# A change to a kernel

A Trainium2 kernel in raw Bass. Each change is traced through the code before it is run; then its result is given, and at the end why.

## The inputs

From the reference program:

~~~python
D_MODEL = 1024
BATCH = 1
SEQ = 2048
DEPTH = 1
CHUNK = 64
ROPE_THETA = 10000.0
EPS = 1e-6
NEG_INF = -1e30
ATT_HEAD_DIM = 64
ATT_WIDTH = D_MODEL // 2
ATT_HEADS = ATT_WIDTH // ATT_HEAD_DIM
ATT_KV_HEADS = ATT_HEADS // 4
ATT_GROUP = ATT_HEADS // ATT_KV_HEADS
KV_WIDTH = ATT_KV_HEADS * ATT_HEAD_DIM
WINDOW = 128
WINDOW_CHUNKS = WINDOW // CHUNK
WIN_KEYS = WINDOW_CHUNKS * CHUNK
HGRN_WIDTH = D_MODEL - ATT_WIDTH
HGRN_EXPAND = 128
HGRN_HEADS = HGRN_WIDTH // HGRN_EXPAND
HGRN_HEAD_K = HGRN_EXPAND
HGRN_HEAD_V = HGRN_WIDTH // HGRN_HEADS
D_MIX = ATT_WIDTH + HGRN_WIDTH
_IN_SIZES = (ATT_WIDTH, KV_WIDTH, KV_WIDTH, ATT_WIDTH,
             HGRN_WIDTH, HGRN_WIDTH, HGRN_WIDTH, HGRN_WIDTH)
P_IN = int(sum(_IN_SIZES))
SPLIT_POINTS = tuple(int(v) for v in np.cumsum(_IN_SIZES)[:-1])
kernel_name = "hybrid_swa_sink_hgrn2_block"
_drawn_inputs = setup_inputs
def setup_inputs(seed: int = 0) -> dict:
    key = jax.random.key(seed)
    ks = jax.random.split(key, 8)
    x = jax.random.normal(ks[0], (BATCH, SEQ, D_MODEL), jnp.float32)
    w_norm_pre = 1.0 + 0.01 * jax.random.normal(ks[1], (DEPTH, D_MODEL), jnp.float32)
    w_in = jax.random.normal(ks[2], (DEPTH, D_MODEL, P_IN), jnp.float32) * D_MODEL ** -0.5
    attn_sinks = 0.5 * jax.random.normal(ks[3], (DEPTH, ATT_HEADS), jnp.float32)
    hgrn_lb = 0.1 * jax.random.normal(ks[4], (DEPTH + 1, HGRN_WIDTH), jnp.float32)
    hgrn_norm = 1.0 + 0.01 * jax.random.normal(ks[5], (DEPTH, HGRN_HEAD_V), jnp.float32)
    w_out = jax.random.normal(ks[6], (DEPTH, D_MIX, D_MODEL), jnp.float32) * D_MIX ** -0.5
    w_norm_post = 1.0 + 0.01 * jax.random.normal(ks[7], (DEPTH, D_MODEL), jnp.float32)
    return {"x": x, "w_norm_pre": w_norm_pre, "w_in": w_in, "attn_sinks": attn_sinks,
            "hgrn_lb": hgrn_lb, "hgrn_norm": hgrn_norm, "w_out": w_out,
            "w_norm_post": w_norm_post}
def setup_inputs(seed=0):
    import zlib
    import numpy as np
    out = dict(_drawn_inputs(seed))
    spreads = {}
    factors = {'w_norm_pre': 3.397, 'attn_sinks': 64.0, 'hgrn_norm': 37.797, 'w_norm_post': 46.243}
    for name, (base, spread) in spreads.items():
        noise = np.random.default_rng([zlib.crc32(name.encode()), seed]).standard_normal(out[name].shape)
        drawn = base * np.exp(spread * noise) if base else spread * noise
        out[name] = __import__('jax').numpy.asarray(drawn.astype(out[name].dtype))
    for name, factor in factors.items():
        out[name] = (out[name] * factor).astype(out[name].dtype)
    return out
~~~

## The kernel

This version passes the check below. Parts that the changes do not touch are left out, as marked.

~~~python
import math
from contextlib import ExitStack
import numpy as np
import concourse.bass as bass
from concourse import mybir
FP32 = mybir.dt.float32
FP32R = mybir.dt.float32r
INT32 = mybir.dt.int32
ALU = mybir.AluOpType
ACT = mybir.ActivationFunctionType
AX = mybir.AxisListType
P = 128
SEQ, D_MODEL = 2048, 1024
N = 512
TILES = SEQ // N
KT = D_MODEL // P
CHUNK = 64
CHUNKS = N // CHUNK
PAIRS = N // P
HEADS = 4
QT = 4
# ... lines 22 to 25 left out
K_TILE, V_TILE = 0, 1
Q0, Z0 = 2, 2 + QT
H0 = Z0 + QT
OUT0 = H0 + 4 * HEADS
WT = OUT0 + KT
ROPE_TILES = [K_TILE] + [Q0 + j for j in range(QT)]
RAW_SLOTS = 4
RAW_SLOT = [w % RAW_SLOTS for w in range(WT)]
SPLIT_SLOT = [s for r in (4, 4, 4, 4, 4, 4, 4, 3, 3) for s in range(r)]
RAW_USES = [RAW_SLOT.count(s) for s in range(RAW_SLOTS)]
assert len(SPLIT_SLOT) == WT and OUT0 == 26
SCORES0 = Z0 + 3
# ... lines 38 to 45 stand in the diff
    return H0 + 4 * h + 1
def value(h):
    return H0 + 4 * h + 2
def gate(h):
    return H0 + 4 * h + 3
# ... lines 51 to 54 left out
FIRST_SPLIT = 2
# ... lines 56 to 58 left out
        self.sem, self.per_tile = sem, per_tile
    def start(self, engine):
        engine.sem_inc(self.sem, self.per_tile)
    def after(self, tile, i):
        assert -self.per_tile <= i < self.per_tile
        return tile * self.per_tile + (self.per_tile + i + 1)
def hybrid_block(nc, x, x_rows, weights, cos, sin, vectors, w_post, squares, out):
    ctx = ExitStack()
    with ctx:
        def sb(name, shape, dt=FP32):
            return ctx.enter_context(nc.sbuf_tensor(name, [P] + shape, dt))
        def sem(name):
            return ctx.enter_context(nc.semaphore(name))
        x_in = sb("x_in", [KT, N])
        h_hi, h_lo = sb("h_hi", [KT, N], FP32R), sb("h_lo", [KT, N], FP32R)
# ... lines 74 to 76 left out
        q_gate = sb("q_gate", [2 * QT, N])
        queries = q_gate[:, 0:QT, :].rearrange("p q n -> p (q n)").rearrange(
            "p (h c j n) -> p h c j n", h=2, c=CHUNKS, j=2)
        k_t = sb("k_t", [2, CHUNK + N])
# ... lines 81 to 87 stand in the diff
        v_r, z_r, h_mix = sb("v_r", [N]), sb("z_r", [N]), sb("h_mix", [N])
        probs = sb("probs", [2, 4, P])
        probs_t = sb("probs_t", [N])
        v_tok = sb("v_tok", [P])
        kv_tok = sb("kv_tok", [2, P])
        a_t = sb("a_t", [P])
# ... lines 94 to 100 stand in the diff
        ident = sq_in[:, 0, :]
        causal = sq_in[:, 1, :].bitcast(INT32)
        first_mask = sb("first_mask", [P])
        w_post_t = sb("w_post_t", [2, N])
        vec = sb("vec", [KT + 1 + 2 * HEADS + 4])
        w_pre, w_head = vec[:, 0:KT], vec[:, KT:KT + 1]
# ... lines 107 to 117 left out
        eps = sb("eps", [1])
        bank = [ctx.enter_context(nc.psum_tensor(f"bank{i}", [P, N], FP32)) for i in range(8)]
        score_b, probs_b, att_b, tok_b, pair_b = bank[3:]
        def acc(w):
            return bank[w % 3]
        y_bank = (score_b, bank[2], bank[0], bank[1]), (probs_b, att_b, tok_b, pair_b)
        x_first = [sem(f"x_first{k}") for k in range(0, KT, 2)]
# ... lines 125 to 128 left out
        stored = [sem(f"stored{i}") for i in range(2)]
        def count(name, per_tile):
            return Count(sem(name), per_tile)
        tile_done = count("tile_done", WT - 2)
        x_summed, y_done = count("x_summed", 1), count("y_done", 8)
# ... lines 134 to 137 left out
        gate_ln, gate_sig = (count(n, QT + HEADS) for n in ("gate_ln", "gate_sig"))
        f_ln, f_sig, f_log, f_exp, f_end = (count(n, HEADS) for n in ("f_ln", "f_sig", "f_log", "f_exp", "f_end"))
# ... lines 140 to 142 left out
        x_squared, h_hi_done = count("x_squared", KT), count("h_hi_done", KT)
        y_squared, x_rstd, y_rstd = count("y_squared", 8), count("x_rstd", 1), count("y_rstd", 4)
        act_step = count("act_step", 2 * (QT + HEADS) + 2 * HEADS + 3 * HEADS * PAIRS + 1 + 4)
        tile_read = count("tile_read", OUT0)
        roped = count("roped", len(ROPE_TILES))
        gate_arg = count("gate_arg", QT + HEADS)
        f_gate, f_scan, f_rel = (count(n, HEADS) for n in ("f_gate", "f_scan", "f_rel"))
# ... lines 150 to 167 stand in the diff
            engine.wait_ge(*loaded(w_loaded[RAW_SLOT[w]], RAW_USES[RAW_SLOT[w]], tile, w // RAW_SLOTS))
        def chunk(c, n=1):
            return slice(c * CHUNK, (c + n) * CHUNK)
# ... lines 171 to 180 left out
            return slice(p * P, (p + 1) * P)
        block = ctx.enter_context(nc.Block())
        @block.sync
# ... lines 184 to 189 stand in the diff
            def load_weights(tile, w):
                sp.wait_ge(lo_split.sem, lo_split.after(tile, before(w, RAW_SLOT)))
                sp.dma_start(w_raw[:, RAW_SLOT[w], :, :],
                             weights[w * P:(w + 1) * P, :].rearrange("p (k m) -> p k m", k=KT)).then_inc(w_loaded[RAW_SLOT[w]], 16)
            def load_residual(t, half):
                k = half * KT // 2
# ... lines 196 to 207 stand in the diff
                    if w == H0:
                        load_x(t + 1, (t + 1) % TILES)
                    if w == WT - 3:
                        load_residual(t, 0)
# ... lines 212 to 227 stand in the diff
                k, part = m // 3, m % 3
                s = SPLIT_SLOT[w]
                stationary, moving = ((w_hi, h_hi), (w_lo, h_hi), (w_hi, h_lo))[part]
                mm = pe.matmul(acc(w)[:, :], stationary[:, s, k, :], moving[:, k, :],
                               start=(m == 0), stop=(m == 3 * KT - 1), skip_group_check=True)
                if last:
                    mm.then_inc(tile_done.sem, 1)
            def out_product(half, k, b, part):
                w = OUT0 + 4 * half + k // 2
                mix, weight = ((mix_hi, w_hi), (mix_lo, w_hi), (mix_hi, w_lo))[part]
                mm = pe.matmul(y_bank[half][b][:, :], mix[:, k, b * P:(b + 1) * P],
# ... lines 239 to 243 left out
            def scores(t, c):
# ... lines 245 to 249 left out
                for b in range(4):
                    g, hp = b // 2, b % 2
                    mm = pe.matmul(score_b[:, pair(b)], queries[:, hp, c, :, :].rearrange("p j n -> p (j n)"),
                                   k_t[:, g, chunk(c, 2)], start=True, stop=True)
                mm.then_inc(scored.sem, 1)
            def turn(t, c):
# ... lines 256 to 258 left out
                for b in range(4):
                    mm = pe.transpose(probs_b[:, pair(b)], probs[:, c % 2, b, :], ident)
                mm.then_inc(turned.sem, 1)
            def weigh(t, c):
                pe.wait_ge(p_turned.sem, p_turned.after(t, c))
                for g in range(2):
                    mm = pe.matmul(att_b[64 * g:64 * g + 64, 0:2 * P], v_tok[:, 64 * g:64 * g + 64],
# ... lines 266 to 294 left out
            def between(t, w, m):
# ... lines 296 to 299 left out
                if m == 4:
                    if 0 <= c < CHUNKS:
                        scores(t, c)
                    if 1 <= c <= CHUNKS:
                        turn(t, c - 1)
                if m == 8:
                    if 1 <= g <= G:
                        pair_turn(t, g - 1)
                    if 0 <= g < G:
# ... lines 309 to 326 stand in the diff
                    if w < 3:
                        pe.wait_ge(y_read.sem, y_read.after(t, (2, 3, 1)[w] - 8))
                    else:
                        pe.wait_ge(tile_read.sem, tile_read.after(t, w - 3))
                    for m in range(3 * KT):
                        if w == 0 and m % 3 == 0:
                            pe.wait_ge(h_lo_done.sem, h_lo_done.after(t, m // 3))
# ... lines 334 to 338 left out
                for i, (k, b) in enumerate(order):
                    for part in range(3):
# ... lines 341 to 343 left out
                        if part == 0 and k == 0 and b:
                            pe.wait_ge(tile_read.sem, tile_read.after(t, OUT0 - 4 + b))
                        if part == 0 and i % 8 == 0 and k == KT - 2:
                            pe.wait_ge(mixh_lo.sem, mixh_lo.after(t, HEADS - 2))
                        mm = out_product(0, k, b, part)
                    if i % 8 == 7:
                        mm.then_inc(tile_done.sem, 1)
                pe.wait_ge(mixh_lo.sem, mixh_lo.after(t, HEADS - 1))
                for b in range(4):
                    for part in range(3):
# ... lines 354 to 361 stand in the diff
                                mm = out_product(1, k, b, part)
                    if w < 3:
                        mm.then_inc(tile_done.sem, 1)
        @block.scalar
        def _(act):
# ... lines 367 to 374 stand in the diff
            def then(tile, instruction):
                instruction.then_inc(act_step.sem, 1)
                act.wait_ge(act_step.sem, act_step.after(tile, links[0]))
                links[0] += 1
            def split_hi(tile, w):
                v = before(w, SPLIT_SLOT)
                if v % WT in (OUT0 + 3, WT - 1):
                    act.wait_ge(y_done.sem, y_done.after(tile, (3 if v % WT == OUT0 + 3 else 7) - (8 if v < 0 else 0)))
                else:
                    place = v % WT - (v % WT > OUT0 + 3)
                    act.wait_ge(tile_done.sem, tile_done.after(tile, place - (tile_done.per_tile if v < 0 else 0)))
                wait_weights(act, tile, w)
                act.activation(w_hi[:, SPLIT_SLOT[w], :, :], w_raw[:, RAW_SLOT[w], :, :], ACT.Copy).then_inc(hi_split.sem, 1)
            def log1p_exp(tile, src, dst):
# ... lines 389 to 401 stand in the diff
            def exp_scores(t, c):
                act.wait_ge(m_sub.sem, m_sub.after(t, c))
                act.activation(sink_d[:, :], sink_d[:, :], ACT.Exp, scale=SCALE)
                act.activation(probs[:, c % 2, :, :], probs[:, c % 2, :, :], ACT.Exp, scale=SCALE).then_inc(p_exp.sem, 1)
            def rstd(tile, src, dst, width, bias=eps[:, :]):
                then(tile, act.activation(dst, src, ACT.Ln, scale=1.0 / width, bias=bias))
                return act.activation(dst, dst, ACT.Exp, scale=-0.5)
            def square_x(tile, k):
                if k == 0:
                    act.wait_ge(x_loaded, tile * 16)
                else:
                    act.wait_ge(x_added.sem, x_added.after(tile, k - 2))
# ... lines 414 to 448 stand in the diff
                        act.wait_ge(o_turned.sem, o_turned.after(t, g - 2))
                        then(t, act.activation(o_tok[:, :], o, ACT.Square, accum_out=o_sq[:, :]))
                        then(t, rstd(t, o_sq[:, :], o_sq[:, :], P))
                        act.activation(o_tok[:, :], o, ACT.Copy, scale=o_sq[:, :]).then_inc(o_normed.sem, 1)
                    for k in H_PARTS.get(s, ()):
                        round_h(t + 1, k)
                    if s - 1 in ROPE_TILES:
                        r = ROPE_TILES.index(s - 1)
                        src, dst = ((f_a, f_b), (f_c, f_d))[r % 2]
                        act.wait_ge(tile_read.sem, tile_read.after(t, s - 1))
                        for b in range(4):
# ... lines 460 to 477 stand in the diff
                        act.activation(probs_t[:, :], probs_b[:, :], ACT.Copy).then_inc(p_turned.sem, 1)
                    if 0 <= g < G:
                        act.wait_ge(to_tok.sem, to_tok.after(t, g))
                        act.activation(kv_tok[:, :, :], tok_b[:, 0:2 * P], ACT.Copy).then_inc(kv_ready.sem, 1)
                    if 0 <= c < 3:
                        exp_scores(t, c)
# ... lines 484 to 490 stand in the diff
                    if 1 <= g <= G and g % PAIRS == 0:
                        head = g // PAIRS - 1
                        act.wait_ge(head_mixed.sem, head_mixed.after(t, head))
                        act.activation(mix_hi[:, QT + head, :], h_mix[:, :], ACT.Copy).then_inc(mixh_hi.sem, 1)
# ... lines 495 to 498 left out
                    if kind == 0:
                        act.wait_ge(f_gate.sem, f_gate.after(t, h))
                        act.activation(f_b[:, :], f_b[:, :], ACT.Ln).then_inc(f_log.sem, 1)
                    if kind == 1:
                        act.wait_ge(f_rel.sem, f_rel.after(t, h))
                        act.activation(decay[:, h % 2, :], g_last[:, :], ACT.Exp)
                        act.activation(f_c[:, :], f_c[:, :], ACT.Exp).then_inc(f_end.sem, 1)
                    for j in MIXA.get(s, ()):
                        act.wait_ge(gated.sem, gated.after(t, CHUNKS - 1))
# ... lines 508 to 516 stand in the diff
                for b in range(4):
                    square_y(t, 1, b)
                    if b == 0:
                        act.wait_ge(y_biased.sem, y_biased.after(t, 0))
                    act.wait_ge(y_squared.sem, y_squared.after(t, 4 + b))
                    rstd(t, y_sq[:, 4 + b:5 + b], y_scale[:, b:b + 1], D_MODEL, y_bias[:, b:b + 1]).then_inc(y_rstd.sem, 1)
                for b, cols in ((0, (0, 1)), (1, (0, 1)), (2, (0, 1)), (3, (0,)), (3, (1,))):
                    pieces = sum(2 - (i in Y_POOL) for i in range(b)) + cols[-1] + 1 - (b in Y_POOL)
                    act.wait_ge(finished.sem, finished.after(t, pieces - 1))
                    if b in Y_POOL:
                        act.wait_ge(finished_pool.sem, finished_pool.after(t, b // 2))
                    act.dma_start(out[bass.ds(t * N + b * P, P), cols[0] * N:(cols[-1] + 1) * N].rearrange("p (h n) -> p h n", n=N),
                                  q_gate[:, 2 * b + cols[0]:2 * b + cols[-1] + 1, :]).then_inc(stored[b // 2], 16)
            assert links[0] == act_step.per_tile, links[0]
# ... lines 531 to 551 stand in the diff
            dve.memset(eps[:, :], EPS)
            dve.memset(carry[:, :, :], 0.0)
            dve.memset(k_t[:, :, :], 0.0)
            dve.memset(v_t[:, 0:CHUNK], 0.0)
# ... lines 556 to 565 stand in the diff
            dve.tensor_tensor(lb_e[:, HEADS:], lb_in[:, HEADS:], lb_m[:, :], ALU.subtract).then_inc(dve_setup, 1)
            dve.wait_ge(act_setup, 1)
            dve.tensor_tensor(lb_m[:, :], lb_e[:, 0:HEADS], lb_e[:, HEADS:], ALU.add).then_inc(lb_step, 1)
# ... lines 569 to 571 left out
            dve.tensor_tensor(lb[:, :], lb_e[:, 0:HEADS], lb_m[:, :], ALU.mult).then_inc(lb_step, 1)
            dve.wait_ge(lb_step, 4)
            dve.tensor_scalar(lb_rest[:, :], lb[:, :], -1.0, 1.0, ALU.mult, ALU.add)
# ... lines 575 to 587 stand in the diff
                w = ROPE_TILES[r]
                src = (f_a, f_c)[r % 2]
                dve.wait_ge(tile_done.sem, tile_done.after(t, w))
                dve.wait_ge(k_dec_done.sem, k_dec_done.after(t, -1))
                dve.wait_ge(roped.sem, roped.after(t, r - 2))
                dve.tensor_copy(src[:, :], acc(w)[:, :]).then_inc(tile_read.sem, 1)
            def rope_turn(t, r):
# ... lines 595 to 600 stand in the diff
                if r == 0:
                    for g in range(2):
                        rows = slice(64 * g, 64 * g + 64)
                        last = dve.tensor_tensor(k_t[rows, g, CHUNK:], a[rows, :], b[rows, :], ALU.add)
                else:
                    dve.wait_ge(stored[0], t * 32 + 32)
# ... lines 607 to 618 stand in the diff
                dve.wait_ge(a_u.sem, a_u.after(t, g))
                dve.scalar_tensor_tensor(after, state, pair_decay[:, h % 2, p:p + 1], pair_b[:, P:2 * P],
                                         ALU.mult, ALU.add).then_inc(state_done.sem, 1)
# ... lines 622 to 641 left out
            def mix_pair(t, g):
# ... lines 643 to 646 left out
                dve.tensor_scalar(h_mix[:, pair(p)], pair_b[:, 3 * P:4 * P], w_head, None, ALU.mult).then_inc(mixed.sem, 1)
                if p == PAIRS - 1:
                    dve.wait_ge(mixed.sem, mixed.after(t, g))
                    dve.tensor_tensor(h_mix[:, :], h_mix[:, :], z_r[:, :], ALU.mult).then_inc(head_mixed.sem, 1)
            def copy_y(t, half, b):
                dve.wait_ge(y_squared.sem, y_squared.after(t, 4 * half + b))
                dve.tensor_tensor(q_gate[:, 2 * b + half, :], y_bank[half][b][:, :], w_post_t[:, half, :], ALU.mult).then_inc(y_read.sem, 1)
            with dve.Fori(0, TILES) as t:
# ... lines 655 to 679 stand in the diff
                        dve.wait_ge(mixh_hi.sem, mixh_hi.after(t, HEADS - 1))
                        dve.tensor_tensor(mix_lo[:, KT - 1, :], h_mix[:, :], mix_hi[:, KT - 1, :], ALU.subtract).then_inc(mixh_lo.sem, 1)
                    for k in H_PARTS.get(s, ()):
                        low_h(t + 1, k)
                    if s - 2 in ROPE_TILES:
                        rope_turn(t, ROPE_TILES.index(s - 2))
# ... lines 686 to 710 stand in the diff
                        dve.wait_ge(f_sig.sem, f_sig.after(t, h_of))
                        then(t, dve.tensor_scalar(f_b[:, :], f_a[:, :], lb_rest[:, h_of:h_of + 1], lb[:, h_of:h_of + 1],
# ... lines 713 to 719 stand in the diff
                        softmax_sums(t, c)
                    if 1 <= c <= CHUNKS:
# ... lines 722 to 728 stand in the diff
                            dve.tensor_copy(k_t[:, :, 0:CHUNK], k_t[:, :, N:])
                            dve.tensor_copy(v_t[:, 0:CHUNK], v_t[:, N:])
                    if kind == 0:
                        dve.wait_ge(f_log.sem, f_log.after(t, h_of))
                        dve.tensor_tensor_scan(f_c[:, :], reset[:, :], f_b[:, :], 0.0, ALU.mult, ALU.add).then_inc(f_scan.sem, 1)
# ... lines 734 to 737 left out
                for b in range(4):
# ... lines 739 to 742 left out
                    dve.wait_ge(y_read.sem, y_read.after(t, 4 + b))
                    for half in range(b in Y_POOL, 2):
                        y = q_gate[:, 2 * b + half, :]
                        dve.scalar_tensor_tensor(y, y, y_scale[:, b:b + 1], x_in[:, 2 * b + half, :], ALU.mult, ALU.add).then_inc(finished.sem, 1)
            assert links[0] == dve_step.per_tile, links[0]
        @block.gpsimd
        def _(pool):
# ... lines 750 to 756 stand in the diff
                pool.tensor_tensor(w_lo[:, s, :, :], w_raw[:, RAW_SLOT[w], :, :], w_hi[:, s, :, :], ALU.subtract).then_inc(lo_split.sem, 1)
            def norm_probs(t, c):
                pr = probs[:, c % 2, :, :]
                pool.wait_ge(p_inv.sem, p_inv.after(t, c))
                pool.tensor_tensor(pr, pr, s_inv[:, :].unsqueeze(2).broadcast_to([P, 4, P]), ALU.mult).then_inc(p_normed.sem, 1)
            def add_x(tile, k):
# ... lines 763 to 773 stand in the diff
                    h_of, kind = divmod(s - 1 - H0, 4) if H0 < s <= OUT0 else (0, None)
                    if kind == 2:
                        pool.wait_ge(f_exp.sem, f_exp.after(t, h_of))
                        pool.wait_ge(a_u.sem, a_u.after(t, PAIRS * h_of - 1))
                        pool.tensor_tensor(k_dec[:, :], f_a[:, :], f_b[:, :], ALU.mult).then_inc(k_dec_done.sem, 1)
# ... lines 779 to 809 left out
def weight_tiles(w_in, w_out):
    head = lambda start, j: slice(start + 64 * j, start + 64 * j + 64)
    starts = np.cumsum([0, 512, 128, 128, 512, 512, 512, 512])
    q_a, k_a, v_a, z_a, q_r, f_r, i_r, z_r = (int(v) for v in starts)
# ... lines 814 to 830 left out
def kernel(x, w_norm_pre, w_in, attn_sinks, hgrn_lb, hgrn_norm, w_out, w_norm_post):
# ... lines 832 to 838 left out
    vectors = np.concatenate([by_partition(w_norm_pre), by_partition(hgrn_norm),
# ... lines 840 to 854 left out
~~~

## The check

Each version is built for the chip and then run in the instruction-level simulator with its race detector on. The run must end, and the outputs must be finite and agree with the reference within bounds. A version can fail by a data race, a semaphore race, a deadlock, NaN or inf, wrong values, a read of memory that it has not written, or a refusal by the build. The simulator fills memory that was never written with NaN and refuses most reads of bytes that still belong to an earlier tile.

## Change 1, to the kernel above

~~~diff
--- before.py
+++ after.py
@@ -38,8 +38,8 @@
 PAIR0 = H0 + 3
 XSQ = [s for s in range(PAIR0 + 3, OUT0) if (s - 1 - H0) % 4 != 0][:KT]
 MIXA = {SCORES0 + CHUNKS + 3: (0, 1), SCORES0 + CHUNKS + 4: (2, 3)}
-XSUM = OUT0
-H_PARTS = {XSUM + 1: (0, 1, 2), XSUM + 2: (3, 4, 5), XSUM + 3: (6, 7)}
+H_PARTS = {OUT0 + 1: (0, 1, 2), OUT0 + 2: (3, 4, 5), OUT0 + 3: (6, 7)}
+XSUM = 2
 def forget(h):
     return H0 + 4 * h
 def query(h):
@@ -81,7 +81,7 @@
         v_t = sb("v_t", [CHUNK + N])
         cos_t, sin_t = sb("cos_t", [N]), sb("sin_t", [N])
         f_a, f_b, f_c, f_d = (sb(f"f_{c}", [N]) for c in "abcd")
-        g_a = sb("g_a", [N])
+        g_a, g_b = sb("g_a", [N]), sb("g_b", [N])
         q_dec = sb("q_dec", [PAIRS, 3, CHUNK])
         k_end = sb("k_end", [PAIRS, 3, CHUNK])
         k_dec = sb("k_dec", [N])
@@ -94,7 +94,7 @@
         o_tok = sb("o_tok", [P])
         carry = sb("carry", [HEADS, P])
         ring = sb("ring", [2, P])
-        x_sq, x_acc = sb("x_sq", [N]), sb("x_acc", [N])
+        x_sq, x_acc, x_scale = sb("x_sq", [N]), sb("x_acc", [N]), sb("x_scale", [N])
         reset = sb("reset", [N])
         ones = sb("ones", [P])
         sq_in = sb("sq_in", [2, P])
@@ -150,18 +150,20 @@
         a_masked, state_done, mixed = (count(n, G) for n in ("a_masked", "state_done", "mixed"))
         head_mixed = count("head_mixed", HEADS)
         m_sub, p_inv, gated = (count(n, CHUNKS) for n in ("m_sub", "p_inv", "gated"))
-        h_scaled, h_lo_done = count("h_scaled", KT), count("h_lo_done", KT)
+        h_lo_done = count("h_lo_done", KT)
+        gate_done = count("gate_done", QT + HEADS)
+        f_arg, f_d_scaled = count("f_arg", HEADS), count("f_d_scaled", HEADS)
         y_read, y_biased, finished = count("y_read", 8), count("y_biased", 1), count("finished", 8 - len(Y_POOL))
-        dve_step = count("dve_step", len(ROPE_TILES) + CHUNKS * 4 + 1 + HEADS * 2)
+        dve_step = count("dve_step", 1 + len(ROPE_TILES) + CHUNKS * 4 + 1 + HEADS * 2)
         dve_setup, lb_step = sem("dve_setup"), sem("lb_step")
-        act_setup = sem("act_setup")
+        act_setup, odd_added, vec_loaded = sem("act_setup"), sem("odd_added"), sem("vec_loaded")
         lo_split = count("lo_split", WT)
         k_dec_done, k_chunk_end, k_end_done = (count(n, HEADS) for n in ("k_dec_done", "k_chunk_end", "k_end_done"))
         p_normed = count("p_normed", CHUNKS)
         mixa_lo, mixh_lo = count("mixa_lo", QT), count("mixh_lo", HEADS)
         x_added = count("x_added", KT - 1)
         y_scaled, finished_pool = count("y_scaled", 2), count("finished_pool", 2)
-        sq_added = sem("sq_added")
+        even_added = sem("even_added")
         def loaded(sems, uses, tile, i, n=1):
             return (sems, tile * (16 * n * uses) + 16 * n * (i + 1))
         def wait_weights(engine, tile, w):
@@ -184,6 +186,7 @@
         def _(sp):
             def load_x(tile, row):
                 sp.wait_ge(h_lo_done.sem, h_lo_done.after(tile, -1))
+                sp.wait_ge(x_squared.sem, x_squared.after(tile, -1))
                 sp.wait_ge(finished.sem, finished.after(tile - 1, -1))
                 sp.wait_ge(finished_pool.sem, finished_pool.after(tile - 1, -1))
                 sp.dma_start(x_in[:, :, :], x[bass.ts(row, P), :].rearrange("p (k n) -> p k n", k=KT)).then_inc(x_loaded, 16)
@@ -196,12 +199,15 @@
                 sp.wait_ge(h_lo_done.sem, h_lo_done.after(t + 1, k + KT // 2 - 1))
                 sp.dma_start(x_in[:, k:k + KT // 2, :].rearrange("p (b h) n -> p b (h n)", h=2),
                              x_rows[bass.ds(t * N + half * 2 * P, 2 * P), :].rearrange("(b p) f -> p b f", p=P)).then_inc(res_loaded, 16)
+            for w in range(FIRST_SPLIT):
+                load_weights(0, w)
             for k in range(0, KT, 2):
                 sp.dma_start(x_in[:, k:k + 2, :], x[0:P, k * N:(k + 2) * N].rearrange("p (k n) -> p k n", n=N)).then_inc(x_first[k // 2], 16)
             with sp.Fori(0, TILES) as t:
-                for w in range(WT):
-                    load_weights(t, w)
-                    if w == 0:
+                for v in range(WT):
+                    w = (v + FIRST_SPLIT) % WT
+                    load_weights(t + (v + FIRST_SPLIT) // WT, w)
+                    if v == 0:
                         sp.wait_ge(roped.sem, roped.after(t, -1))
                         sp.dma_start(cos_t[:, :], cos[bass.ts(t, P), :]).then_inc(tables_loaded, 16)
                         sp.dma_start(sin_t[:, :], sin[bass.ts(t, P), :]).then_inc(tables_loaded, 16)
@@ -212,16 +218,15 @@
                     if w == WT - 1:
                         load_residual(t, 1)
             for w in range(FIRST_SPLIT):
-                load_weights(TILES, w)
-            for w in range(FIRST_SPLIT):
                 wait_weights(sp, TILES, w)
             sp.wait_ge(stored[0], 32 * (TILES + 1))
-            sp.wait_ge(stored[1], 48 * (TILES + 1))
+            sp.wait_ge(stored[1], 48 * TILES + 32)
         @block.tensor
         def _(pe):
             for c in (tile_done, x_summed, y_done, scored, turned, weighed, to_tok, a_u, o_done, o_turned):
                 c.start(pe)
             def sum_x(tile):
+                pe.wait_ge(y_read.sem, y_read.after(tile, -4))
                 pe.wait_ge(x_added.sem, x_added.after(tile, KT - 2))
                 pe.matmul(probs_b[:, :], ones[:, :], x_acc[:, :], start=True, stop=True).then_inc(x_summed.sem, 1)
             def products(w, m, last):
@@ -309,18 +314,14 @@
                         pair_to_tok(t, g)
                 if m == 12 and 1 <= c <= CHUNKS:
                     weigh(t, c - 1)
-                if m == 12 and w == XSUM:
-                    sum_x(t + 1)
+                if m == 0 and w == XSUM:
+                    sum_x(t)
                 if m == 16 and 0 <= g < G:
                     pair_products(t, g)
             pe.wait_ge(dve_setup, 1)
-            for k in range(0, KT, 2):
-                pe.wait_ge(sq_added, k // 2 + 1)
-                mm = pe.matmul(probs_b[:, :], ones[:, :], q_gate[:, k, :], start=(k == 0), stop=(k == KT - 2))
-            mm.then_inc(x_summed.sem, 1)
-            for i in range(5):
+            for i in range(3):
                 pe.matmul(tok_b[:, :], ones[:, :], reset[:, :], start=True, stop=True)
-            pe.wait_ge(stored[1], 48)
+            pe.wait_ge(stored[1], 32)
             with pe.Fori(0, TILES) as t:
                 for w in range(OUT0):
                     pe.wait_ge(lo_split.sem, lo_split.after(t, w))
@@ -354,8 +355,6 @@
                         mm = out_product(0, KT - 1, b, part)
                 for w in range(4):
                     pe.wait_ge(lo_split.sem, lo_split.after(t, OUT0 + 4 + w))
-                    if w == 0:
-                        pe.wait_ge(x_rstd.sem, x_rstd.after(t + 1, 0))
                     for b in range(4):
                         for k in (2 * w, 2 * w + 1):
                             for part in range(3):
@@ -367,8 +366,8 @@
             for c in (hi_split, gate_ln, gate_sig, f_ln, f_sig, f_log, f_exp, f_end, p_exp, p_turned, kv_ready,
                       o_normed, mixa_hi, mixh_hi, x_squared, h_hi_done, y_squared, x_rstd, y_rstd, act_step):
                 c.start(act)
+            act.dma_start(vec[:, :], vectors).then_inc(vec_loaded, 16)
             act.preload_act_table_set("natural_log_exp_and_others")
-            act.dma_start(vec[:, :], vectors).then_inc(stored[1], 16)
             for i in range(2):
                 act.dma_start(sq_in[:, i, :], squares[:, i * P:(i + 1) * P]).then_inc(stored[1], 16)
             links = [0]
@@ -389,13 +388,10 @@
                 then(tile, act.activation(dst, src, ACT.Abs))
                 then(tile, act.activation(dst, dst, ACT.Exp, scale=-1.0))
                 return act.activation(dst, dst, ACT.Ln, bias=1.0)
-            def gate_first(t, w, i):
-                act.wait_ge(tile_done.sem, tile_done.after(t, w))
-                if i == QT:
-                    act.wait_ge(tile_read.sem, tile_read.after(t, Z0 + QT - 1))
-                elif i:
-                    act.wait_ge(tile_read.sem, tile_read.after(t, Z0 + i - 1 if i < QT else gate(i - QT - 1)))
-                log1p_exp(t, acc(w)[:, :], g_a[:, :]).then_inc(gate_ln.sem, 1)
+            def gate_first(t, i):
+                act.wait_ge(tile_read.sem, tile_read.after(t, Z0 + i if i < QT else gate(i - QT)))
+                act.wait_ge(gate_done.sem, gate_done.after(t, i - 1))
+                log1p_exp(t, g_b[:, :], g_a[:, :]).then_inc(gate_ln.sem, 1)
             def gate_second(t, i):
                 act.wait_ge(gate_arg.sem, gate_arg.after(t, i))
                 act.activation(g_a[:, :], g_a[:, :], ACT.Exp).then_inc(gate_sig.sem, 1)
@@ -414,35 +410,36 @@
                 dst = x_acc if k == 0 else x_sq
                 act.activation(dst[:, :], x_in[:, k, :], ACT.Square).then_inc(x_squared.sem, 1)
             def round_h(tile, k):
-                act.wait_ge(h_scaled.sem, h_scaled.after(tile, k))
-                act.activation(h_hi[:, k, :], x_in[:, k, :], ACT.Copy).then_inc(h_hi_done.sem, 1)
+                act.activation(h_hi[:, k, :], x_in[:, k, :], ACT.Copy, scale=w_pre[:, k:k + 1]).then_inc(h_hi_done.sem, 1)
             def square_y(t, half, b):
                 i = 4 * half + b
                 act.wait_ge(y_done.sem, y_done.after(t, i))
                 act.wait_ge(y_squared.sem, y_squared.after(t, i - 1))
                 act.activation(f_c[:, :], y_bank[half][b][:, :], ACT.Square, accum_out=y_sq[:, i:i + 1]).then_inc(y_squared.sem, 1)
-            for k in range(KT):
-                if k % 2 == 0:
-                    act.wait_ge(x_first[k // 2], 16)
-                act.activation(q_gate[:, k, :], x_in[:, k, :], ACT.Square).then_inc(x_squared.sem, 1)
             for h in range(2):
                 act.dma_start(w_post_t[:, h, :], w_post[:, h * N:(h + 1) * N]).then_inc(stored[0], 16)
             act.wait_ge(dve_setup, 2)
             act.activation(lb_e[:, :], lb_e[:, :], ACT.Exp).then_inc(act_setup, 1)
-            split_hi(0, 0)
-            act.wait_ge(x_summed.sem, x_summed.after(0, 0))
-            act.activation(x_acc[:, :], probs_b[:, :], ACT.Ln, scale=1.0 / D_MODEL, bias=eps[:, :]).then_inc(act_setup, 1)
-            act.wait_ge(act_setup, 2)
-            act.activation(x_acc[:, :], x_acc[:, :], ACT.Exp, scale=-0.5).then_inc(x_rstd.sem, 1)
-            for k in range(KT):
+            for w in range(FIRST_SPLIT):
+                split_hi(0, w)
+            act.wait_ge(vec_loaded, 16)
+            def first_square(k):
+                act.activation(q_gate[:, k, :], x_in[:, k, :], ACT.Square).then_inc(x_squared.sem, 1)
+            for k in range(0, KT, 2):
+                act.wait_ge(x_first[k // 2], 16)
                 round_h(0, k)
-                if k == 5:
-                    split_hi(0, 1)
+                round_h(0, k + 1)
+                first_square(k)
+            for k in range(1, KT, 2):
+                first_square(k)
             with act.Fori(0, TILES) as t:
                 for s in range(WT):
                     g, c = s - PAIR0, s - SCORES0
                     h, kind = divmod(s - 1 - H0, 4) if H0 < s <= OUT0 else (0, None)
                     z = s - 1 - Z0 if 0 <= s - 1 - Z0 < QT else None
+                    if s == XSUM:
+                        act.wait_ge(x_summed.sem, x_summed.after(t, 0))
+                        rstd(t, probs_b[:, :], x_scale[:, :], D_MODEL).then_inc(x_rstd.sem, 1)
                     if 1 <= g <= G:
                         o = tok_b[:, 2 * P:3 * P]
                         act.wait_ge(o_done.sem, o_done.after(t, g - 1))
@@ -460,18 +457,16 @@
                             act.dma_start(dst[32 * b:32 * b + 32, :],
                                           src[32 * (b ^ 1):32 * (b ^ 1) + 32, :]).then_inc(swapped[r % 2], 16)
                     if z is not None:
-                        gate_first(t, s - 1, z)
+                        gate_first(t, z)
                     if kind == 0:
-                        act.wait_ge(tile_done.sem, tile_done.after(t, forget(h)))
-                        act.wait_ge(k_dec_done.sem, k_dec_done.after(t, h - 1))
-                        act.wait_ge(roped.sem, roped.after(t, QT))
-                        log1p_exp(t, acc(forget(h))[:, :], f_a[:, :]).then_inc(f_ln.sem, 1)
+                        act.wait_ge(tile_read.sem, tile_read.after(t, forget(h)))
+                        log1p_exp(t, f_b[:, :], f_a[:, :]).then_inc(f_ln.sem, 1)
                     if kind == 1:
                         act.wait_ge(f_scan.sem, f_scan.after(t, h))
                         act.activation(f_d[:, :], f_c[:, :], ACT.Exp)
                         act.activation(f_b[:, :], f_c[:, :], ACT.Exp, scale=-1.0).then_inc(f_exp.sem, 1)
                     if kind == 3:
-                        gate_first(t, gate(h), QT + h)
+                        gate_first(t, QT + h)
                     if 1 <= c <= CHUNKS:
                         act.wait_ge(turned.sem, turned.after(t, c - 1))
                         act.activation(v_tok[:, :], att_b[:, 2 * P:3 * P], ACT.Copy)
@@ -484,7 +479,7 @@
                     if z is not None:
                         gate_second(t, z)
                     if kind == 0:
-                        act.wait_ge(tile_read.sem, tile_read.after(t, forget(h)))
+                        act.wait_ge(f_arg.sem, f_arg.after(t, h))
                         act.activation(f_a[:, :], f_a[:, :], ACT.Exp).then_inc(f_sig.sem, 1)
                     if kind == 3:
                         gate_second(t, QT + h)
@@ -508,9 +503,6 @@
                         act.activation(mix_hi[:, j, :], q_gate[:, QT + j, :], ACT.Copy).then_inc(mixa_hi.sem, 1)
                     if s in XSQ:
                         square_x(t + 1, XSQ.index(s))
-                    if s == XSUM:
-                        act.wait_ge(x_summed.sem, x_summed.after(t + 1, 0))
-                        rstd(t, probs_b[:, :], x_acc[:, :], D_MODEL).then_inc(x_rstd.sem, 1)
                     if s == OUT0 + 4:
                         for b in range(4):
                             square_y(t, 0, b)
@@ -531,21 +523,17 @@
         @block.vector
         def _(dve):
             for c in (tile_read, roped, gate_arg, f_gate, f_scan, f_rel, a_masked, state_done, mixed,
-                      head_mixed, m_sub, p_inv, gated, h_scaled, h_lo_done, y_read, y_biased, finished, dve_step):
+                      head_mixed, m_sub, p_inv, gated, gate_done, f_arg, f_d_scaled, h_lo_done, y_read, y_biased, finished, dve_step):
                 c.start(dve)
             links = [0]
             def then(tile, instruction):
                 instruction.then_inc(dve_step.sem, 1)
                 dve.wait_ge(dve_step.sem, dve_step.after(tile, links[0]))
                 links[0] += 1
-            def scale_h(tile, k):
-                if k == 0:
-                    dve.wait_ge(x_rstd.sem, x_rstd.after(tile, 0))
-                dve.scalar_tensor_tensor(x_in[:, k, :], x_in[:, k, :], w_pre[:, k:k + 1], x_acc[:, :],
-                                         ALU.mult, ALU.mult).then_inc(h_scaled.sem, 1)
             def low_h(tile, k):
                 dve.wait_ge(h_hi_done.sem, h_hi_done.after(tile, k))
-                dve.tensor_tensor(h_lo[:, k, :], x_in[:, k, :], h_hi[:, k, :], ALU.subtract).then_inc(h_lo_done.sem, 1)
+                dve.scalar_tensor_tensor(h_lo[:, k, :], x_in[:, k, :], w_pre[:, k:k + 1], h_hi[:, k, :],
+                                         ALU.mult, ALU.subtract).then_inc(h_lo_done.sem, 1)
             dve.memset(ones[:, :], 1.0)
             dve.memset(reset[:, :].rearrange("p (c n) -> p c n", n=CHUNK)[:, :, 1:CHUNK], 1.0)
             dve.memset(reset[:, :].rearrange("p (c n) -> p c n", n=CHUNK)[:, :, 0:1], 0.0).then_inc(dve_setup, 1)
@@ -556,10 +544,7 @@
             dve.memset(a_t[:, :], 0.0)
             dve.memset(first_mask[:, 0:CHUNK], NEG_INF)
             dve.memset(first_mask[:, CHUNK:P], 0.0)
-            for k in range(0, KT, 2):
-                dve.wait_ge(x_squared.sem, x_squared.after(0, k + 1))
-                dve.tensor_tensor(q_gate[:, k, :], q_gate[:, k, :], q_gate[:, k + 1, :], ALU.add).then_inc(sq_added, 1)
-            dve.wait_ge(stored[1], 48)
+            dve.wait_ge(vec_loaded, 16)
             dve.tensor_tensor(lb_m[:, :], lb_in[:, 0:HEADS], lb_in[:, HEADS:], ALU.max).then_inc(lb_step, 1)
             dve.wait_ge(lb_step, 1)
             dve.tensor_tensor(lb_e[:, 0:HEADS], lb_in[:, 0:HEADS], lb_m[:, :], ALU.subtract)
@@ -575,13 +560,20 @@
             dve.tensor_scalar(sink8[:, :], sink_in, 1.0 / SCALE, None, ALU.mult)
             dve.wait_ge(hi_split.sem, hi_split.after(0, 0))
             dve.tensor_tensor(w_lo[:, 0, :, :], w_raw[:, 0, :, :], w_hi[:, 0, :, :], ALU.subtract).then_inc(lo_split.sem, 1)
-            for k in range(0, KT, 2):
-                scale_h(0, k)
-                scale_h(0, k + 1)
-                if k:
-                    dve.wait_ge(h_lo_done.sem, h_lo_done.after(0, k - 1))
+            for k in range(KT):
                 low_h(0, k)
-            low_h(0, KT - 1)
+            for i in range(QT):
+                if i < QT - 1:
+                    dve.wait_ge(x_squared.sem, x_squared.after(0, QT + 1 + i))
+                    if i:
+                        dve.wait_ge(odd_added, i)
+                    dve.tensor_tensor(x_acc[:, :], x_acc[:, :] if i else q_gate[:, 1, :], q_gate[:, 3 + 2 * i, :],
+                                      ALU.add).then_inc(odd_added, 1)
+                else:
+                    dve.wait_ge(even_added, QT - 1)
+                    dve.wait_ge(odd_added, QT - 1)
+                    dve.tensor_tensor(x_acc[:, :], x_acc[:, :], x_sq[:, :], ALU.add).then_inc(x_added.sem, x_added.per_tile)
+            dve.wait_ge(stored[1], 32)
             def per_chunk(ap):
                 return ap.rearrange("p (c n) -> p c n", n=CHUNK)
             def rope_copy(t, r):
@@ -595,6 +587,8 @@
                 a, b = ((f_a, f_b), (f_c, f_d))[r % 2]
                 if r == 0:
                     dve.wait_ge(tables_loaded, t * 32 + 32)
+                    dve.tensor_tensor(cos_t[:, :], cos_t[:, :], x_scale[:, :], ALU.mult)
+                    then(t, dve.tensor_tensor(sin_t[:, :], sin_t[:, :], x_scale[:, :], ALU.mult))
                 dve.wait_ge(*loaded(swapped[r % 2], (3, 2)[r % 2], t, r // 2, 4))
                 dve.tensor_tensor(a[:, :], a[:, :], cos_t[:, :], ALU.mult)
                 then(t, dve.tensor_tensor(b[:, :], b[:, :], sin_t[:, :], ALU.mult))
@@ -607,12 +601,16 @@
                     last = dve.tensor_tensor(queries[:, (r - 1) // 2, :, (r - 1) % 2, :], per_chunk(a[:, :]),
                                              per_chunk(b[:, :]), ALU.add)
                 last.then_inc(roped.sem, 1)
-            def gate_first(t, w, i):
+            def gate_scale(t, w, i):
+                dve.wait_ge(tile_done.sem, tile_done.after(t, w))
+                dve.wait_ge(gate_done.sem, gate_done.after(t, i - 1))
+                dve.tensor_tensor(g_b[:, :], acc(w)[:, :], x_scale[:, :], ALU.mult).then_inc(tile_read.sem, 1)
+            def gate_first(t, i):
                 dve.wait_ge(gate_ln.sem, gate_ln.after(t, i))
-                dve.scalar_tensor_tensor(g_a[:, :], acc(w)[:, :], 0.0, g_a[:, :], ALU.min, ALU.subtract).then_inc(gate_arg.sem, 1)
-            def gate_second(t, w, i, dst):
+                dve.scalar_tensor_tensor(g_a[:, :], g_b[:, :], 0.0, g_a[:, :], ALU.min, ALU.subtract).then_inc(gate_arg.sem, 1)
+            def gate_second(t, i, dst):
                 dve.wait_ge(gate_sig.sem, gate_sig.after(t, i))
-                dve.tensor_tensor(dst, acc(w)[:, :], g_a[:, :], ALU.mult).then_inc(tile_read.sem, 1)
+                dve.tensor_tensor(dst, g_b[:, :], g_a[:, :], ALU.mult).then_inc(gate_done.sem, 1)
             def carry_state(t, g):
                 h, p = divmod(g, PAIRS)
                 state, after = states(g)
@@ -655,25 +653,34 @@
                 for s in range(WT):
                     g, c = s - PAIR0, s - SCORES0
                     h_of, kind = divmod(s - 1 - H0, 4) if H0 < s <= OUT0 else (0, None)
+                    if 0 <= s - 1 - Z0 < QT:
+                        gate_scale(t, s - 1, s - 1 - Z0)
+                    if kind == 3:
+                        gate_scale(t, gate(h_of), QT + h_of)
+                    if kind == 0:
+                        dve.wait_ge(tile_done.sem, tile_done.after(t, forget(h_of)))
+                        dve.wait_ge(k_dec_done.sem, k_dec_done.after(t, h_of - 1))
+                        dve.wait_ge(roped.sem, roped.after(t, QT))
+                        dve.tensor_tensor(f_b[:, :], acc(forget(h_of))[:, :], x_scale[:, :], ALU.mult).then_inc(tile_read.sem, 1)
                     if s - 1 in ROPE_TILES:
                         rope_copy(t, ROPE_TILES.index(s - 1))
                     if s - 1 == V_TILE:
                         dve.wait_ge(tile_done.sem, tile_done.after(t, V_TILE))
-                        dve.tensor_copy(v_t[:, CHUNK:], acc(V_TILE)[:, :]).then_inc(tile_read.sem, 1)
+                        dve.wait_ge(x_rstd.sem, x_rstd.after(t, 0))
+                        dve.tensor_tensor(v_t[:, CHUNK:], acc(V_TILE)[:, :], x_scale[:, :], ALU.mult).then_inc(tile_read.sem, 1)
                     if kind == 2:
                         dve.wait_ge(tile_done.sem, tile_done.after(t, query(h_of)))
                         dve.wait_ge(o_done.sem, o_done.after(t, PAIRS * h_of - 1))
+                        dve.wait_ge(f_d_scaled.sem, f_d_scaled.after(t, h_of))
                         dve.tensor_tensor(q_dec[:, :, 0::2, :], by_pair(acc(query(h_of))[:, :]), by_pair(f_d[:, :]),
                                           ALU.mult).then_inc(tile_read.sem, 1)
                         dve.wait_ge(tile_done.sem, tile_done.after(t, value(h_of)))
-                        dve.tensor_copy(v_r[:, :], acc(value(h_of))[:, :]).then_inc(tile_read.sem, 1)
+                        dve.tensor_tensor(v_r[:, :], acc(value(h_of))[:, :], x_scale[:, :], ALU.mult).then_inc(tile_read.sem, 1)
                         dve.wait_ge(f_end.sem, f_end.after(t, h_of))
                         d = decay[:, h_of % 2, :].rearrange("p (q c) -> p q c", c=2)
                         dve.tensor_tensor(pair_decay[:, h_of % 2, :], d[:, :, 0], d[:, :, 1], ALU.mult)
                         dve.wait_ge(tile_read.sem, tile_read.after(t, query(h_of)))
                         dve.tensor_tensor(q_dec[:, :, 1, :], q_dec[:, :, 2, :], decays(h_of, 0), ALU.mult)
-                    for k in H_PARTS.get(s, ()):
-                        scale_h(t + 1, k)
                     if 1 <= g <= G and c >= CHUNKS:
                         mix_pair(t, g - 1)
                     if g == G:
@@ -686,25 +693,25 @@
                     if 0 <= c < CHUNKS:
                         softmax_first(t, c)
                     if 0 <= s - 1 - Z0 < QT:
-                        gate_first(t, s - 1, s - 1 - Z0)
+                        gate_first(t, s - 1 - Z0)
                     if kind == 0:
                         dve.wait_ge(f_ln.sem, f_ln.after(t, h_of))
-                        dve.scalar_tensor_tensor(f_a[:, :], acc(forget(h_of))[:, :], 0.0, f_a[:, :], ALU.min,
-                                                 ALU.subtract).then_inc(tile_read.sem, 1)
+                        dve.scalar_tensor_tensor(f_a[:, :], f_b[:, :], 0.0, f_a[:, :], ALU.min, ALU.subtract).then_inc(f_arg.sem, 1)
                     if kind == 1:
                         dve.wait_ge(f_exp.sem, f_exp.after(t, h_of))
                         then(t, dve.tensor_copy(g_last[:, :], per_chunk(f_c[:, :])[:, :, CHUNK - 1]))
                         dve.tensor_tensor(per_chunk(f_c[:, :]), g_last[:, :].unsqueeze(2).broadcast_to([P, CHUNKS, CHUNK]),
                                           per_chunk(f_c[:, :]), ALU.subtract).then_inc(f_rel.sem, 1)
+                        dve.tensor_tensor(f_d[:, :], f_d[:, :], x_scale[:, :], ALU.mult).then_inc(f_d_scaled.sem, 1)
                     if kind == 3:
-                        gate_first(t, gate(h_of), QT + h_of)
+                        gate_first(t, QT + h_of)
                     if 1 <= g <= G and c < CHUNKS:
                         mix_pair(t, g - 1)
                     if 0 <= c < 3:
                         softmax_sums(t, c)
                     if 0 <= s - 1 - Z0 < QT:
-                        dve.wait_ge(stored[1], t * 48 + 48)
-                        gate_second(t, s - 1, s - 1 - Z0, q_gate[:, s - 1 - Z0 + QT, :])
+                        dve.wait_ge(stored[1], t * 48 + 32)
+                        gate_second(t, s - 1 - Z0, q_gate[:, s - 1 - Z0 + QT, :])
                     if 0 <= g < G and kind == 0:
                         carry_state(t, g)
                     if kind == 0:
@@ -713,7 +720,7 @@
                                                   ALU.mult, ALU.add))
                         dve.tensor_scalar(f_a[:, :], f_b[:, :], -1.0, 1.0, ALU.mult, ALU.add).then_inc(f_gate.sem, 1)
                     if kind == 3:
-                        gate_second(t, gate(h_of), QT + h_of, z_r[:, :])
+                        gate_second(t, QT + h_of, z_r[:, :])
                     if 0 <= g < G and kind != 0:
                         carry_state(t, g)
                     if 3 <= c < CHUNKS:
@@ -722,7 +729,7 @@
                         gates = q_gate[:, QT:, chunk(c - 1)]
                         dve.wait_ge(weighed.sem, weighed.after(t, c - 1))
                         if c == 1:
-                            dve.wait_ge(tile_read.sem, tile_read.after(t, Z0 + QT - 1))
+                            dve.wait_ge(gate_done.sem, gate_done.after(t, QT - 1))
                         dve.tensor_tensor(gates, att_b[:, 0:2 * P].rearrange("p (j n) -> p j n", j=QT), gates,
                                           ALU.mult).then_inc(gated.sem, 1)
                         if c == CHUNKS:
@@ -750,7 +757,6 @@
             for c in (lo_split, k_dec_done, k_chunk_end, k_end_done, p_normed, mixa_lo, mixh_lo, x_added,
                       y_scaled, finished_pool):
                 c.start(pool)
-            x_added.start(pool)
             def split_lo(tile, w):
                 pool.wait_ge(hi_split.sem, hi_split.after(tile, w))
                 s = SPLIT_SLOT[w]
@@ -763,11 +769,13 @@
                 pool.wait_ge(x_squared.sem, x_squared.after(tile, k))
                 pool.wait_ge(x_added.sem, x_added.after(tile, k - 2))
                 pool.tensor_tensor(x_acc[:, :], x_acc[:, :], x_sq[:, :], ALU.add).then_inc(x_added.sem, 1)
-            for k in (1, 3, 5):
-                pool.wait_ge(h_hi_done.sem, h_hi_done.after(0, k))
-                pool.wait_ge(h_lo_done.sem, h_lo_done.after(0, k - 1))
-                pool.tensor_tensor(h_lo[:, k, :], x_in[:, k, :], h_hi[:, k, :], ALU.subtract).then_inc(h_lo_done.sem, 1)
+            pool.wait_ge(lo_split.sem, lo_split.after(0, 0))
             split_lo(0, 1)
+            for i in range(1, QT):
+                pool.wait_ge(x_squared.sem, x_squared.after(0, i))
+                if i > 1:
+                    pool.wait_ge(even_added, i - 1)
+                pool.tensor_tensor(x_sq[:, :], x_sq[:, :] if i > 1 else q_gate[:, 0, :], q_gate[:, 2 * i, :], ALU.add).then_inc(even_added, 1)
             with pool.Fori(0, TILES) as t:
                 for s in range(WT):
                     g, c = s - PAIR0, s - SCORES0
~~~

### Trace

1. Hunks in order.
- `XSUM` becomes 2, and `H_PARTS` is keyed on OUT0 (26).
- `g_b` and `x_scale` are added, 2048 B each.
- `h_scaled` and `sq_added` go. `gate_done`, `f_arg`, `f_d_scaled`, `odd_added`, `even_added` and `vec_loaded` arrive; `dve_step` grows by 1.
- SP: `load_x` gains an `x_squared` wait, the weight loop is rotated by two, and `stored[1]` drops to 32 plus 48 a tile.
- PE: `sum_x(t)` moves to w=2, m=0, and the `x_rstd` wait at half 1 goes.
- ACT: `round_h` uses `scale=w_pre`, first-tile squares are reordered, and rstd goes to `x_scale` at s=2.
- DVE: every `acc` evacuation multiplies by `x_scale`; `f_d`, `cos_t` and `sin_t` are scaled in place; gates go through `g_b`.
- Pool: sums even squares, and the second `x_added.start(pool)` goes.

2. Does the algebra hold? h is now x·w_pre without rstd. `ones` spreads the token sum over all partitions, so `x_scale` is one factor per column, and columns of `acc` are tokens. K and Q take it through `cos_t`/`sin_t`; V, z gates, forget, value and HGRN gate directly; HGRN query through `f_d`. That covers all 26 input tiles. `low_h` forms x·w_pre − h_hi, the remainder of the same product.

3. First-tile sum. Squares run 0,2,4,6,1,3,5,7 and `x_squared` starts at 8. Pool i=1 waits idx 1 (q0,q2 done), then adds q4 and q6 behind `even_added`. DVE i=0 waits idx 5 (six squares, 1 and 3 included), i=1 idx 6, i=2 idx 7. The final add waits for 3 on both semaphores. Values agree, and each in-place add waits on its predecessor.

4. Can `x_added` be met early? Pool starts it at 7 once, and DVE adds `x_added.per_tile`, 7. `sum_x(0)` waits 7+6+1=14, needing both. Tile 1 k=1 waits `after(1,-1)`=14, again both, so ACT does not overwrite `x_sq` before DVE has read it. A multi-count increment on a compute instruction is new in the printed code. The Trainium skill (Quick Reference) speaks of compute semaphores by 1, while `start` already adds several in one instruction. A small residual risk.

5. Is `x_scale` written before read and protected afterwards? On DVE at s=2 the V read waits `x_rstd.after(t,0)` and precedes `rope_turn` r=0, the next reader. Everything later follows on DVE. Overwrite in t+1: ACT waits `x_summed`, and PE's `sum_x` waits `y_read.after(t+1,-4)`, which is copy idx 4 of tile t. DVE issues that after all its `x_scale` reads, the last being `gate_scale` at s=26. Ordered.

6. `probs_b`. The y half 1, b=0 user is y_read idx 4: start 8, `after(t,-4)`=8t+5, exactly that copy, and the copy itself waits the ACT square. Next writer is a transpose; its probabilities come through `exp_scores`, issued on ACT after rstd's linked Ln read. The removed `x_rstd` wait only shielded a sum that used to sit in half 0, before half 1; the last ACT read there is `p_turned`, which `weigh` already awaits on PE.

7. Does `round_h(t+1)` now overwrite `h_hi` under running matmuls? It lost its `h_scaled` wait. ACT at s=26 runs `gate_first`, waiting `tile_read` of gate(3)=25, whose DVE reader waited `tile_done` 25. That is the last input tile, and matmuls complete in program order. `H_PARTS` starts at s=27. DVE's `h_lo` writes follow the same `tile_done`. Closed.

8. `tile_read` order on DVE: tile 0 at s=1, 1 at s=2, 2–5 at s=3–6, 6–9 at s=7–10, 10 at s=11, 11 and 12 at s=13, 13 at s=14, repeating to 25 at s=26. Index equals tile, as the PE waits assume.

9. Could the early DVE waits deadlock? At s=15 DVE waits `tile_done` 14 and `k_dec_done` of head 0. `softmax_first` at s=15 already needed scores c=6, issued at w=15, so the former is weaker. `k_dec` needs `f_exp` (ACT, s=12) and `a_u` 4h−1. For h=1 that is `a_u` 3, from w=16, with `k_dec` wanted by DVE at s=19. ACT at s=2 waits for PE w=2, whose weights were split before. No cycle in the printed lines; some pool lines are left out.

10. Buffers `f_a`, `f_b`, `g_b`. DVE writes `f_b` after `k_dec_done` and `roped`; ACT reads it before `f_ln`; DVE rewrites it after `f_sig`. `g_b` is rewritten after `gate_done(i-1)`, and ACT's Abs read finished before `gate_ln`. `f_d` scaling follows `f_exp`; the ACT rewrite for the next head waits `f_scan`, later on DVE than q_dec's read.

11. Loads. `load_x(t+1)` waits tile t's squares and `h_lo`. `cos_t` reload waits `roped.after(t,-1)`, after in-place scaling and use. SP issues weights 0,1, then 2..33, 0,1; raw slot 0 is reused behind `lo_split.after(t+1,-2)`, the tile in w=32. `stored[1]`: 32 first, 48 a tile, final 48·4+32. `vec` has its own semaphore before ACT and DVE read it. Pool's lo-split of tile 1 now waits DVE's tile 0.

12. Space. SPLIT_SLOT uses four slots. If the left-out buffers at 74–76 are raw, hi, lo (16384 each) and two mix tiles (16384 each), the visible sum is: x/h 49152, weights 49152, mix 32768, q_gate 16384, k_t/v_t 6912, tables 4096, f/g 12288, q_dec/k_end/k_dec 8192, v_r group 6144, probs 6144, tokens 2560, carry/ring 3072, x_ 6144, constants 8192, vec 84: 211284 B. The Trainium skill's SBUF page gives about 208 KiB (212992), leaving about 1.7 KB for the few-column tensors. Tight, yet those are tens of bytes each.

13. No fault follows from the printed lines. The riskiest new access is the unguarded `h_hi` rewrite at s=27, closed by `tile_read.after(t, ... gate(i - QT))` at s=26. Residual doubts are space and the count-of-7 increment. The forecast is a pass.

Verdict before the run: it passes the check (chance of passing: 80 in 100).

### Result

The version passed the check.

## Why change 1 passed

A near version failed with a semaphore race:

~~~text
SemaphoreRace: SP (I-91) waits for semaphore $171 lo_split >= 35, which can be met by DVE (I-2865) (incremented it to 35) and also by Pool (I-3699) (incremented it to 36): on hardware the wait may pass after either.
~~~

From that version to this one:

~~~diff
--- before.py
+++ after.py
@@ -770,4 +770,5 @@
                 pool.wait_ge(x_added.sem, x_added.after(tile, k - 2))
                 pool.tensor_tensor(x_acc[:, :], x_acc[:, :], x_sq[:, :], ALU.add).then_inc(x_added.sem, 1)
+            pool.wait_ge(lo_split.sem, lo_split.after(0, 0))
             split_lo(0, 1)
             for i in range(1, QT):
~~~

The near version broke at the first use of `lo_split`. DVE splits tile 0 (`w_lo[:, 0, :, :]` from `w_raw[:, 0, :, :]`) and Pool splits tile 1, and both add 1 to the same semaphore. `lo_split.start(pool)` gives 34 (WT), so `after(0, 0)` is 35. SP's `load_weights` waits for that value before refilling a raw slot; the wait is likely the one for w = 4, the next user of slot 0.

`split_lo` waits only for `hi_split`, an ACT count, which does not order Pool against DVE. Without the added line Pool could supply the 35th count while DVE had not yet split tile 0, and SP's load would overwrite the raw weights. The near version's message names this pair: DVE to 35, Pool to 36, either able to meet SP's wait. That Pool arrives first is not run.

`pool.wait_ge(lo_split.sem, lo_split.after(0, 0))` makes Pool's increment follow DVE's. The earlier kernel needed no such line: Pool's loop waited `h_lo_done.after(0, k - 1)`, DVE counts issued after DVE's split. This change removes that loop, and with it the order. The rule, that one wait must not be meetable by either of two unordered increments, comes from the message.

The trace in hindsight. One clause of step 1 is false: not every `acc` evacuation multiplies by `x_scale`, since `rope_copy` stays a plain `dve.tensor_copy(src[:, :], acc(w)[:, :])` and the query tile is multiplied by `f_d`; step 2 has this right, and the verdict does not rest on it. Step 11 touches the deciding line in one clause, "Pool's lo-split of tile 1 now waits DVE's tile 0", without deriving the 35 or naming the removed waits that made it necessary; step 1 leaves the new wait out, and step 13 ranks the `h_hi` rewrite as riskiest instead. The result settles, for the build and simulator, the space doubt of step 12 and the count-of-7 increment of step 4; the chip is not run. Step 12 assumed the buffers left out and the small tensors, and step 9 rested on left-out Pool and PE lines.

To carry over. When a change removes a block whose waits incidentally ordered two engines that increment one semaphore, check that another wait still orders the increment that a consumer's wait on the lower count does not count, either after the increments it counts or after that wait.
